# A change to a kernel

A Trainium2 kernel in raw Bass. Each change is traced through the code before it is run; then its result is given, and at the end why.

## The inputs

From the reference program:

~~~python
D_MODEL = 1024
BATCH = 1
SEQ = 512
DEPTH = 1
MEM_TOKENS = 256
D_FF = 2816
NORM_EPS = 1e-6
GDN_HEADS = 4
GDN_HEAD_DIM = 128
GDN_WIDTH = GDN_HEADS * GDN_HEAD_DIM
GDN_CONV = 4
GDN_CHUNK = 64
MOBA_HEADS = 4
MOBA_HEAD_DIM = 64
MOBA_WIDTH = MOBA_HEADS * MOBA_HEAD_DIM
MOBA_BLOCK = 256
MOBA_TOPK = 3
MOBA_Q_BLOCK = 128
MEM_HEADS = 4
MEM_HEAD_DIM = 64
MEM_WIDTH = MEM_HEADS * MEM_HEAD_DIM
D_MIX = GDN_WIDTH + MOBA_WIDTH + MEM_WIDTH
IN_SPLITS = (GDN_WIDTH, GDN_WIDTH, GDN_WIDTH, GDN_WIDTH, GDN_HEADS, GDN_HEADS,
             MOBA_WIDTH, MOBA_WIDTH, MOBA_WIDTH, MEM_WIDTH)
kernel_name = "hymba_gdn_moba_macaron_layer"
_drawn_inputs = setup_inputs
def setup_inputs(seed: int = 0) -> dict:
    key = jax.random.key(seed)
    ks = jax.random.split(key, 24)
    f32 = jnp.float32
    L = DEPTH
    d_in = sum(IN_SPLITS)
    def dense(k, fan_in, fan_out):
        return jax.random.normal(k, (L, fan_in, fan_out), f32) * fan_in ** -0.5
    def gain(k, n):
        return 1.0 + 0.02 * jax.random.normal(k, (L, n), f32)
    dt = jnp.exp(jax.random.uniform(ks[8], (L, GDN_HEADS), f32, math.log(1e-3), math.log(1e-1)))
    return {
        "x": jax.random.normal(ks[0], (BATCH, SEQ, D_MODEL), f32),
        "mem": jax.random.normal(ks[1], (BATCH, MEM_TOKENS, D_MODEL), f32),
        "ffn1_norm": gain(ks[2], D_MODEL),
        "ffn1_w_gate": dense(ks[3], D_MODEL, D_FF),
        "ffn1_w_up": dense(ks[4], D_MODEL, D_FF),
        "ffn1_w_down": dense(ks[5], D_FF, D_MODEL),
        "mix_norm": gain(ks[6], D_MODEL),
        "w_in": dense(ks[7], D_MODEL, d_in),
        "gdn_conv_w": jax.random.normal(ks[9], (L, GDN_CONV, 3 * GDN_WIDTH), f32) * GDN_CONV ** -0.5,
        "gdn_a_log": jnp.log(jax.random.uniform(ks[10], (L, GDN_HEADS), f32, 1.0, 16.0)),
        "gdn_dt_bias": dt + jnp.log(-jnp.expm1(-dt)),
        "gdn_out_norm": gain(ks[11], GDN_HEAD_DIM),
        "moba_q_norm": gain(ks[12], MOBA_HEAD_DIM),
        "moba_k_norm": gain(ks[13], MOBA_HEAD_DIM),
        "mem_norm": gain(ks[14], D_MODEL),
        "w_mem_kv": dense(ks[15], D_MODEL, 2 * MEM_WIDTH),
        "mem_q_norm": gain(ks[16], MEM_HEAD_DIM),
        "mem_k_norm": gain(ks[17], MEM_HEAD_DIM),
        "w_out": dense(ks[18], D_MIX, D_MODEL),
        "ffn2_norm": gain(ks[19], D_MODEL),
        "ffn2_w_gate": dense(ks[20], D_MODEL, D_FF),
        "ffn2_w_up": dense(ks[21], D_MODEL, D_FF),
        "ffn2_w_down": dense(ks[22], D_FF, D_MODEL),
    }
def setup_inputs(seed=0):
    import zlib
    import numpy as np
    out = dict(_drawn_inputs(seed))
    spreads = {}
    factors = {'ffn1_norm': 5.773,
     'mix_norm': 4.022,
     'gdn_out_norm': 20.352,
     'moba_q_norm': 196.241,
     'moba_k_norm': 144.86,
     'mem_norm': 32.981,
     'mem_q_norm': 27.458,
     'mem_k_norm': 33.616,
     'ffn2_norm': 34.517}
    for name, (base, spread) in spreads.items():
        noise = np.random.default_rng([zlib.crc32(name.encode()), seed]).standard_normal(out[name].shape)
        drawn = base * np.exp(spread * noise) if base else spread * noise
        out[name] = __import__('jax').numpy.asarray(drawn.astype(out[name].dtype))
    for name, factor in factors.items():
        out[name] = (out[name] * factor).astype(out[name].dtype)
    return out
~~~

## The kernel

This version passes the check below. Parts that the changes do not touch are left out, as marked.

~~~python
from contextlib import ExitStack
import concourse.bass as bass
from concourse import mybir
F32 = mybir.dt.float32
F32R = mybir.dt.float32r
ALU = mybir.AluOpType
ACT = mybir.ActivationFunctionType
AX = mybir.AxisListType
P = 128
T = 512
NC_ = T // P
D = 1024
KD = D // P
M = 256
MC = M // P
FG = 2816 // 256
H = 4
DH = 64
EPS = 1e-6
SCALE = DH ** -0.5
LEVELS = 7
SLOPES = [2.0 ** (-8.0 * (h + 1) / H) for h in range(H)]
# ... lines 23 to 48 left out
C_ID, C_UP, C_ONE, C_NEG, C_LEV = 0, P, 2 * P, 3 * P, 4 * P
# ... lines 50 to 62 left out
def build(nc, stream, fast_stream, x_in, mem_in, ab_in, small_in, const_in, out):
    with ExitStack() as ctx:
# ... lines 65 to 68 left out
        def place(name, shape, dt=F32, at=None):
# ... lines 70 to 99 left out
        ratt, _, _ = place("ratt", [P, 6, NC_, 2])
# ... lines 101 to 106 left out
        rowmax, _, _ = place("rowmax", [P, 4])
        negmax, _, _ = place("negmax", [P, 4])
# ... lines 109 to 117 left out
        mv, _, _ = place("mv", [P, NC_, M])
        ck, _, _ = place("ck", [P, 2, M])
        cv, _, _ = place("cv", [P, MC, M])
# ... lines 121 to 143 left out
        mem_prob = [place(f"mem_prob{i}", [P, M], at=(spare if i < 2 else xt_at + two + one) + i % 2 * M * 4)[0]
# ... lines 145 to 157 left out
        memx, _, nxt = place("memx", [P, KD, M], at=kt_at)
        memhi, _, nxt = place("memhi", [P, KD, M], F32R, at=nxt)
        memlo, _, nxt = place("memlo", [P, KD, M], F32R, at=nxt)
        memsq, _, _ = place("memsq", [P, KD, M], at=cq_at)
        warm, _, _ = place("warm", [P, T], F32R, at=mid)
        msum, _, _ = place("msum", [P, M], at=at_at + 3 * M * 4)
        p6_at = nxt2
        mksq, _, nxt2 = place("mksq", [P, 2, M], at=nxt2)
        ck_rows, _, _ = place("ck_rows", [P, MC, M], at=spare)
# ... lines 167 to 185 left out
        psum = [ctx.enter_context(nc.psum_tensor(f"bank{i}", [P, T], F32)) for i in range(8)]
        ident, upper = cst[:, C_ID:C_ID + P], cst[:, C_UP:C_UP + P]
        ones, negmask = cst[:, C_ONE:C_ONE + P], cst[:, C_NEG:C_NEG + P]
# ... lines 189 to 191 left out
        def over_heads(ap):
            return ap.unsqueeze(1).broadcast_to([P, H, DH])
# ... lines 194 to 200 left out
        def product(q, r):
            return slice(M + P * r + DH * q, M + P * r + DH * q + DH)
        def y_out(j, q):
            return slice(P * j + DH * q, P * j + DH * q + DH)
        def s_out(j, q):
            return slice(M + P * j + DH * q, M + P * j + DH * q + DH)
        def step(bank):
            return psum[bank][:, M:T].rearrange("p (j q t) -> p j q t", j=2, q=2)
# ... lines 209 to 264 left out
        dve_chain = sem("dve_chain")
# ... lines 266 to 285 left out
        gates_ready, rqk_ready, ratt_ready = sem("gates_ready"), sem("rqk_ready"), sem("ratt_ready")
# ... lines 287 to 295 left out
        s_ps, nm_ready, exp_done, pr_ready, pt_ps, pt_sb, pv_done, yb_hi, yb_lo = (
            sem(n) for n in ("s_ps", "nm_ready", "exp_done", "pr_ready", "pt_ps", "pt_sb", "pv_done",
# ... lines 298 to 321 left out
        SCORE_BANKS, TURN_BANKS = (2, 3), (7, 0)
# ... lines 323 to 401 left out
        def _(pool):
# ... lines 403 to 440 left out
            def masks(pair, l):
# ... lines 442 to 449 left out
                mask = level(l).unsqueeze(1).broadcast_to([P, 2 * H, DH])
# ... lines 451 to 477 left out
        def _(act):
# ... lines 479 to 504 left out
            def x_high(stage, gain, d):
                A.activation(x_hi[stage][:, d, :], x[:, d, :], ACT.Copy, scale=col(gain + d)).then_inc(a_hi, 1)
# ... lines 507 to 524 left out
            A.activation(gain_qk[:, 0:1], col(S_MQ), ACT.Copy, scale=col(S_MK)).then_inc(gain_ready, 1)
            A.activation(gain_qk[:, 1:2], col(S_CQ), ACT.Copy, scale=col(S_CK)).then_inc(gain_ready, 1)
            for i in range(2):
                act.wait_ge(mem_sems[i], 16)
                for k in range(4 * i, 4 * i + 4):
                    A.activation(memhi[:, k, :], memx[:, k, :], ACT.Copy, scale=col(S_GMEM + k)).then_inc(mem_hi, 1)
# ... lines 531 to 543 left out
            for c in range(MC):
                A.activation(ck_rows[:, c, :], psum[4 + c][:, 0:M], ACT.Copy).then_inc(ck_raw, 1)
                A.activation(mksq[:, c, :], psum[4 + c][:, 0:M], ACT.Square).then_inc(ck_sq, 1)
# ... lines 547 to 678 left out
                t_high(f, T_4)
                pieces_high(f, 0, 5, 3)
                hidden_high(f, 2)
            ffn_start(0)
            ffn_bodies(0)
            weight_hi(U_IN)
            def qk_square(q):
                act.wait_ge(qkv_ready, q + 1)
                if q == 4:
                    act.wait_ge(qk_turned, 1)
                A.activation(sqk[:, q % 4, :], qkv[:, q, :], ACT.Square).then_inc(sqk_ready, 1)
            def qk_row_copy(g):
                act.wait_ge(qk_rows, g + 1)
                A.activation(sqk[:, 0, :], psum[6][:], ACT.Copy).then_inc(qk_row_sb, 1)
            x_parts(1, S_GM, lambda d: act.wait_ge(x_added, KD * (FG - 1) + d + 1))
            weight_hi(U_IN + 1)
            for n in range(6):
                if n != 1:
                    weight_hi(U_IN + n + 2)
                if n == 0:
                    sqrt(1, NC_)
                    sqrt(2, MC)
                    sqrt(3, 4 * MC)
                for q in (2 * n, 2 * n + 1):
                    act.wait_ge(conv_done, q + 1)
                    A.activation(qkv[:, q, :], psum[CONV_BANKS[q % 2]][:], ACT.Silu).then_inc(qkv_ready, 1)
                    if q == 1:
                        weight_hi(U_IN + 3)
                    if q < 4:
                        qk_square(q)
                    elif q == 5:
                        qk_row_copy(0)
                    elif q == 7:
                        for t in (5, 6, 7, 4):
                            qk_square(t)
                    elif q == 9:
                        qk_row_copy(1)
            def square(i):
                src = (cq, mq, mk)[i // 2][:, i % 2, :]
                act.wait_ge(p_evac, 16 + i + 1)
                if i >= 4:
                    act.wait_ge(sqa_used, i - 3)
                A.activation(sqa[:, i % 4, :], src, ACT.Square).then_inc(sqa_ready, 1)
            def att_row_copy():
                act.wait_ge(att_summed, 1)
                A.activation(sqa[:, 2, :], psum[7][:], ACT.Copy).then_inc(att_row_sb, 1)
            def prep_decay(c):
                g = PREP_BANKS[c][0]
                act.wait_ge(dpre, c + 1)
                A.activation(decs[c][:], decs[c][:], ACT.Exp).then_inc(dexp, 1)
                A.activation(heads(g), heads(g), ACT.Exp).then_inc(eg_ready, 1)
            def prep_keys(c):
                act.wait_ge(prep_ps[3], c + 1)
                for h in range(H):
                    A.activation(kt[:, c, h, :], heads(PREP_BANKS[c][1])[:, h, :], ACT.Copy,
                                 scale=gcol(G_ET, h, c)).then_inc(kt_ready, 1)
            def prep_values(c):
                act.wait_ge(prep_ps[4], c + 1)
                for h in range(H):
                    A.activation(qkv[:, 8 + h, c * P:(c + 1) * P], heads(PREP_BANKS[c][2])[:, h, :],
                                 ACT.Copy, scale=gcol(G_IRK, h, c)).then_inc(bv_ready, 1)
            def level_copy(pair, l):
                act.wait_ge(y_ps, n_y(pair, l) + 1)
                if l < LAST:
                    for e in range(2):
                        A.activation(ty[pair][:, :, M + P * e:M + P * (e + 1)],
                                     psum[Y_BANKS[e]][:, 0:M].rearrange("p (j t) -> p j t", j=2),
                                     ACT.Copy).then_inc(y_sb, 1)
                    A.activation(ty[pair][:, :, 0:M], psum[T_BANK][:, :].rearrange("p (j t) -> p j t", j=2),
                                 ACT.Copy).then_inc(y_sb, 1)
                else:
                    y = ty[pair][half[1], :, :].rearrange("p j t -> p (j t)")[:, 0:T]
                    A.activation(y, psum[Y_BANKS[0]][half[1], :], ACT.Copy).then_inc(y_sb, 1)
                    for r in reversed(half):
                        A.activation(xt[r, 2 * pair:2 * pair + 2, :, r], pairs_of(T_BANK)[r, :, :, :],
                                     ACT.Copy).then_inc(y_sb, 1)
            def mem_weights(p, e):
                c, t = divmod(p, 2)
                a = 2 * p + e
                act.wait_ge(nm_ready, a + 1)
# ... lines 759 to 765 stand in the diff
                A.activation(mem_ptr[:], psum[TURN_BANKS[0]][:, :].rearrange("p (e b t) -> p e b t", e=2, b=MC),
                             ACT.Copy).then_inc(pt_sb, 1)
            def weights(p, e):
                c, t = divmod(p, 2)
                w = P * (c + 1)
                a = 2 * (NM + p) + e
                act.wait_ge(nm_ready, a + 1)
                act.wait_ge(pr_ready, a - 3)
                A.activation(prob[a % 4][:, 0:w], prob[a % 4][:, 0:w], ACT.Exp, bias=negmax[:, a % 4:a % 4 + 1],
                             scale=SLOPES[2 * t + e], accum_out=rowsum[:, a % 4:a % 4 + 1]).then_inc(exp_done, 1)
            def copy_both(p):
                n = p // 2 + 1
                act.wait_ge(pt_ps, n_turn(p) + 1)
                A.activation(ptr[p % 2][:, :, 0:n, :], psum[TURN_BANKS[0]][:, 0:2 * n * P].rearrange(
                    "p (e b t) -> p e b t", e=2, b=n), ACT.Copy).then_inc(pt_sb, 1)
            def copy(p, e):
                n = p // 2 + 1
                act.wait_ge(pt_ps, n_turn(p) + e + 1)
                A.activation(ptr[p % 2][:, e, 0:n, :], heads(TURN_BANKS[e])[:, 0:n, :], ACT.Copy).then_inc(pt_sb, 1)
            def result(p):
                c, t = divmod(p, 2)
                act.wait_ge(pv_done, NM + p + 1)
                A.activation(ahi[:, 4 + t, c * P:(c + 1) * P], psum[TURN_BANKS[0]][:, 0:P], ACT.Copy).then_inc(yb_hi, 1)
            def mem_result(t):
                act.wait_ge(ym_ready, NM)
                A.activation(ahi[:, 6 + t, :], cq[:, t, :], ACT.Copy).then_inc(ym_hi, 1)
            def scan_v(c):
                act.wait_ge(v_ps, c + 1)
                if c >= 1:
                    act.wait_ge(o_ps, c)
                A.activation(vsb[:], heads(SCAN_BANK), ACT.Copy).then_inc(v_sb, 1)
            def o_row_copy():
                act.wait_ge(o_rows, NC_ - 1)
                act.wait_ge(s_upd, 4 * (NC_ - 1))
                act.wait_ge(o_ps, NC_ - 1)
                A.activation(state[:, 0, 0:NC_ - 1, :], heads(STAT_BANK)[:, 0:NC_ - 1, :], ACT.Copy).then_inc(o_row_sb, 1)
            def silu_z(t):
                act.wait_ge(p_evac, 22 + t + 1)
                A.activation(z[:, t, :], z[:, t, :], ACT.Silu).then_inc(z_ready, 1)
            def scan_o(c):
                act.wait_ge(o_ps, c + 1)
                A.activation(qkv[:, 0:H, c * P:(c + 1) * P], heads(O_BANKS[c]), ACT.Copy).then_inc(o_sb, 1)
                A.activation(qkv[:, H:2 * H, c * P:(c + 1) * P], heads(O_BANKS[c]), ACT.Square).then_inc(o_sb, 1)
            sqrt(4, 32)
            weight_hi(U_IN + 8)
            act.wait_ge(g_dve, 1)
            A.activation(gate(G_EXP), gate(G_NEG), ACT.Exp).then_inc(g_act, 1)
            A.activation(gate(G_EB), gate(G_B), ACT.Exp, scale=-1.0).then_inc(g_act, 1)
            A.activation(rowmax[:], small[:, S_ALOG:S_ALOG + H], ACT.Exp).then_inc(g_act, 1)
            act.wait_ge(g_dve, 2)
            A.activation(gate(G_LN), gate(G_EXP), ACT.Ln).then_inc(g_act, 1)
            A.activation(gate(G_LB), gate(G_EB), ACT.Ln).then_inc(g_act, 1)
            act.wait_ge(rqk_ready, 1)
            act.wait_ge(g_act, 4)
            A.activation(gates[:, G_GK, :], rqk[:, H:2 * H, :].rearrange("p h c -> p (h c)"),
                         ACT.Ln).then_inc(g_act, 1)
            square(0)
            square(1)
            act.wait_ge(g_dve, 4)
            A.activation(gate(G_EG, 3), gate(G_GC, 3), ACT.Exp).then_inc(g_act, 1)
            weight_hi(U_IN + 9)
            weight_hi(U_IN + 10)
            sqrt(5, 16, 32)
            mem_weights(0, 0)
            act.wait_ge(gates_ready, 1)
            prep_decay(0)
            mem_weights(0, 1)
            prep_keys(0)
            square(2)
            square(3)
            prep_values(0)
            prep_decay(1)
            weight_hi(U_IN + 11)
            mem_weights(1, 0)
            mem_weights(1, 1)
            square(4)
            square(5)
            prep_keys(1)
            prep_values(1)
            att_row_copy()
            weight_hi(U_OUT)
            A.activation(pairs_pick[:], cst[:, C_PICK + 4:C_PICK + 8].unsqueeze(2).broadcast_to([P, 4, DH]),
# ... lines 848 to 952 left out
        def _(dve):
            V = nc.vector
            links = [0]
            def link(ins):
                links[0] += 1
                ins.then_inc(dve_chain, 1)
                dve.wait_ge(dve_chain, links[0])
            def mean(n, src, dst, scale):
                V.tensor_scalar(dst, src, scale, EPS, ALU.mult, ALU.add).then_inc(mean_ready, 1)
                dve.wait_ge(mean_ready, n + 1)
            def rsqrt(n, width, dst, done, c0=0):
# ... lines 964 to 969 left out
                V.scalar_tensor_tensor(out=dst, in0=t, scalar=1.5, in1=i0, op0=ALU.add,
# ... lines 971 to 976 left out
            def sum_tiles(sq, done):
                link(V.tensor_tensor(sq[:, 0:4, :], sq[:, 0:4, :], sq[:, 4:8, :], ALU.add))
                link(V.tensor_tensor(sq[:, 0:2, :], sq[:, 0:2, :], sq[:, 2:4, :], ALU.add))
                V.tensor_tensor(sq[:, 0, :], sq[:, 0, :], sq[:, 1, :], ALU.add).then_inc(done, 1)
# ... lines 981 to 991 left out
            def x_stat_wide(stage, n):
# ... lines 993 to 995 left out
                link(V.tensor_tensor(sq[:, 0:4, :], sq[:, 0:4, :], sq[:, 4:8, :], ALU.add))
# ... lines 997 to 999 left out
                link(V.tensor_tensor(sq[:, 0:2, :], sq[:, 0:2, :], sq[:, 2:4, :], ALU.add))
# ... lines 1001 to 1006 left out
                link(V.tensor_tensor(wide, sq[:, 0, :], sq[:, 1, :], ALU.add))
# ... lines 1008 to 1019 left out
                V.scalar_tensor_tensor(out=rbc[:], in0=total, scalar=1.5, in1=sq[:, 5, :], op0=ALU.add,
# ... lines 1021 to 1043 left out
            def mem_fold():
                dve.wait_ge(mem_sq, 1)
                link(V.tensor_tensor(memsq[:, 0:4, :], memsq[:, 0:4, :], memsq[:, 4:8, :], ALU.add))
            def mem_sums():
                link(V.tensor_tensor(memsq[:, 0:2, :], memsq[:, 0:2, :], memsq[:, 2:4, :], ALU.add))
                V.tensor_tensor(msum[:, :], memsq[:, 0, :], memsq[:, 1, :], ALU.add).then_inc(mem_sum, 1)
            def mem_norms():
# ... lines 1051 to 1057 left out
                by_head = rmem[:, 0:2, :].unsqueeze(3).broadcast_to([P, 2, MC, H])
# ... lines 1059 to 1065 left out
            def ck_scale():
                dve.wait_ge(ck_raw, MC)
                rows = ck_rows[:].rearrange("p c (h d) -> p (c h) d", h=H)
                V.tensor_tensor(rows, rows, rmk[:].rearrange("p c h -> p (c h)").unsqueeze(2).broadcast_to(
# ... lines 1070 to 1128 left out
            def first_sums(f, i, g):
# ... lines 1130 to 1136 left out
                link(V.tensor_tensor(s_[:, 0:2 * PIECE], r[:, PIECE:3 * PIECE], r[:, 2 * PIECE:4 * PIECE], ALU.add))
            def other_sums(f, i, g):
                r, s_ = raw_of(f, g), sums[f][g]
                V.tensor_tensor(s_[:, 2 * PIECE:3 * PIECE], s_[:, 0:PIECE], r[:, 3 * PIECE:4 * PIECE],
                                ALU.add).then_inc(s_ready, 1)
                dve.wait_ge(s_ready, 4 * (FAST * f + i) + 2 * g + 1)
                V.tensor_tensor(s_[:, 3 * PIECE:4 * PIECE], s_[:, 2 * PIECE:3 * PIECE], r[:, 0:PIECE],
                                ALU.add).then_inc(s_ready, 1)
# ... lines 1145 to 1155 left out
            def combine(f, i, g):
# ... lines 1157 to 1161 left out
                V.tensor_tensor(xb[:, HALF:T], yb[:, HALF:T], p6[:, g, :], ALU.add).then_inc(c22_done, 1)
            def fix(f, i, g):
# ... lines 1164 to 1167 left out
                V.tensor_tensor(yb[:, HALF:T], yb[:, HALF:T], u2[:, g, :], ALU.add).then_inc(y_fixed, 1)
# ... lines 1169 to 1182 left out
            def ffn_add(before, d):
                dve.wait_ge(down_done, before + (d + 1))
                V.scalar_tensor_tensor(out=x[:, d, :], in0=psum[4 + d % 4][:], scalar=0.5, in1=x[:, d, :],
                                       op0=ALU.mult, op1=ALU.add).then_inc(x_added, 1)
            def ffn(f):
# ... lines 1188 to 1196 left out
                if f == 0:
# ... lines 1198 to 1200 left out
                    for c in range(MC):
                        V.tensor_copy(cv[:, c, :], psum[4 + c][:, M:2 * M]).then_inc(cv_raw, 1)
                    link(V.tensor_reduce(rmk[:].rearrange("p c h -> p (c h)"),
                                         mksq[:].rearrange("p c (h d) -> p (c h) d", h=H), AX.X, ALU.add))
# ... lines 1205 to 1299 left out
            def conv(q):
# ... lines 1301 to 1306 left out
                for j in (1, 2):
                    link(V.scalar_tensor_tensor(out=o, in0=i[:, j:j + T], scalar=col(w + j), in1=o,
                                                op0=ALU.mult, op1=ALU.add))
                V.scalar_tensor_tensor(out=o, in0=i[:, 3:3 + T], scalar=col(w + 3), in1=o,
                                       op0=ALU.mult, op1=ALU.add).then_inc(conv_done, 1)
# ... lines 1312 to 1314 left out
            for q in range(12):
# ... lines 1316 to 1322 left out
                conv(q)
                if q == 9:
                    dve.wait_ge(qk_turned, 1)
                    V.tensor_scalar(token_sums(msq_[:, 0:16]), turned_sums, 1.0, EPS, ALU.mult,
                                    ALU.add).then_inc(qk_read, 1)
            def mv_evacuate(c):
                q = 12 + c
                tile = psum[in_bank(q)]
                dve.wait_ge(p_done, q + 1)
                V.tensor_scalar(mv[:, c, :], tile[:, 0:M], rtm[:, 1, c:c + 1], None, ALU.mult).then_inc(dve_chain, 1)
                V.scalar_tensor_tensor(out=gate_hc(G_A)[:, :, c], in0=tile[:, M:M + H], scalar=rtm[:, 1, c:c + 1],
                                       in1=small[:, S_DT:S_DT + H], op0=ALU.mult, op1=ALU.add).then_inc(dve_chain, 1)
                V.tensor_scalar(gate_hc(G_B)[:, :, c], tile[:, M + H:MV], rtm[:, 1, c:c + 1], None,
                                ALU.mult).then_inc(p_evac, 1)
                links[0] += 2
            dve.wait_ge(qk_turned, 2)
            dve.wait_ge(qk_read, 1)
            mean(4, turned_sums, token_sums(msq_[:, 16:32]), 1.0)
            def split_columns(src, values):
                link(V.tensor_copy(column_parts[:, 0, :], src))
                return V.tensor_tensor(column_parts[:, 1, :], values, column_parts[:, 0, :].bitcast(F32), ALU.subtract)
            def spread_blocks(turned_rows, c0):
                rows = turned_rows.rearrange("p (s t) -> p s t", s=2).unsqueeze(1).broadcast_to([P, H, 2, DH])
                own = cst[:, c0:c0 + 4].unsqueeze(2).unsqueeze(3).broadcast_to([P, H, 2, DH])
                return V.tensor_tensor(blocks.rearrange("p (h s) t -> p h s t", s=2), rows, own, ALU.mult)
            def decay_blocks():
                dve.wait_ge(g_pe, 2)
                spread_blocks(psum[6][:, P:2 * P], C_BLK).then_inc(g_dve, 1)
            def mk_blocks():
                dve.wait_ge(mkbc_ps, 1)
                spread_blocks(psum[0][:, 0:P], C_BLK + 4).then_inc(mk_ready, 1)
            V.memset(columns_[:], 0.0).then_inc(dve_chain, 1)
            links[0] += 1
            mv_evacuate(0)
            mv_evacuate(1)
            dve.wait_ge(dve_chain, links[0])
            dve.wait_ge(conv_done, 12)
            rsqrt(4, 32, rqk[:].rearrange("p t c -> p (t c)"), rqk_ready)
            mv_evacuate(2)
            mv_evacuate(3)
            dve.wait_ge(p_evac, 16)
            dve.wait_ge(dve_chain, links[0])
            V.scalar_tensor_tensor(out=gate(G_NEG), in0=gate(G_A), scalar=-1.0, in1=gate(G_A), op0=ALU.mult,
                                   op1=ALU.min).then_inc(g_dve, 1)
            dve.wait_ge(g_act, 1)
            V.tensor_scalar(gate(G_EXP), gate(G_EXP), 1.0, None, ALU.add).then_inc(dve_chain, 1)
            links[0] += 1
            dve.wait_ge(g_act, 2)
            link(V.tensor_scalar(gate(G_EB), gate(G_EB), 1.0, None, ALU.add))
            V.reciprocal(gate(G_BETA), gate(G_EB)).then_inc(g_dve, 1)
            evacuate(16, cq[:, 0, :])
            dve.wait_ge(g_act, 4)
            link(V.scalar_tensor_tensor(out=gate(G_LN), in0=gate(G_A), scalar=0.0, in1=gate(G_LN), op0=ALU.max,
                                        op1=ALU.add))
            V.scalar_tensor_tensor(out=gate_hc(G_G), in0=gate_hc(G_LN), scalar=-1.0,
                                   in1=rowmax[:].unsqueeze(2).broadcast_to([P, H, NC_]), op0=ALU.mult,
                                   op1=ALU.mult).then_inc(g_dve, 1)
            dve.wait_ge(g_pe, 1)
            link(V.tensor_copy(gates[:, G_GC:G_GC + 2, :], psum[6][:, 64:96].rearrange("p (n m) -> p n m", n=2)))
            V.tensor_copy(picks[:], cst[:, C_PICK:C_PICK + 4])
            split_columns(psum[6][:, 64:80], psum[6][:, 64:80])
            V.tensor_tensor(gate(G_GT), gate(G_GL), gate(G_GC), ALU.subtract).then_inc(g_dve, 1)
            evacuate(17, cq[:, 1, :])
            dve.wait_ge(g_act, 7)
            link(V.scalar_tensor_tensor(out=gate(G_GK), in0=gate(G_GK), scalar=-2.0, in1=gate(G_GC), op0=ALU.mult,
                                        op1=ALU.add))
            link(V.tensor_tensor(gate(G_GK), gate(G_GK), gate(G_LB), ALU.add))
            rq = rqk[:, 0:H, :].rearrange("p h c -> p (h c)")
            rk = rqk[:, H:2 * H, :].rearrange("p h c -> p (h c)")
            link(V.tensor_tensor(gates[:, G_RKB, :], rk, gates[:, G_BETA, :], ALU.mult))
            link(V.tensor_scalar(gate(G_SR), gate(G_EG), -1.0, None, ALU.mult))
            link(V.tensor_tensor(gates[:, G_IRK, :], rk, msq_[:, 16:32], ALU.mult))
            link(V.tensor_tensor(gates[:, G_ET, :], rk, gates[:, G_ET, :], ALU.mult))
            link(V.tensor_tensor(gates[:, G_ET, :], gates[:, G_RKB, :], gates[:, G_ET, :], ALU.mult))
            V.tensor_scalar(rq, rq, float(P) ** -0.5, None, ALU.mult).then_inc(gates_ready, 1)
            def mem_norm():
                dve.wait_ge(sqa_used, 2)
                mean(5, psum[7][:, 32:48], msq_[:, 32:48], 1.0 / DH)
                decay_blocks()
                rsqrt(5, 16, ratt[:, 4:6, :, :].rearrange("p t c e -> p (t c e)"), dve_chain, 32)
# ... lines 1403 to 1409 stand in the diff
                     msq_[:, 0:32].rearrange("p (j c e) -> p j c e", j=4, c=NC_), 1.0 / DH)
            def qk_norm_end():
                rsqrt(6, 32, ratt[:, 0:4, :, :].rearrange("p t c e -> p (t c e)"), dve_chain)
                links[0] += 1
                dve.wait_ge(dve_chain, links[0])
                keys = ratt[:, 2:4, :, :].rearrange("p t c e -> p (t c e)")
                split_columns(keys, keys)
                for h in range(H):
                    r = ratt[:, h // 2, :, h % 2]
                    V.tensor_scalar(r, r, SCALE / SLOPES[h], None, ALU.mult).then_inc(ratt_ready, 1)
            def mk_scale(t):
                dve.wait_ge(mkbc_ps, t + 2)
                V.scalar_tensor_tensor(out=mk[:, t, :], in0=psum[0][:], scalar=gain_qk[:, 0:1],
                                       in1=mk[:, t, :], op0=ALU.mult, op1=ALU.mult).then_inc(mk_ready, 1)
            def prep_decay(c):
                dve.wait_ge(prep_ps[0], c + 1)
                if 1 <= c <= 2:
                    dve.wait_ge(at_ready, 2 * c)
                    dve.wait_ge(pt_ready, c)
                for h in range(H):
                    i = V.scalar_tensor_tensor(out=decs[c][:, h, :], in0=heads(PREP_BANKS[c][0])[:, h, :],
                                               scalar=gcol(G_GK, h, c), in1=negmask, op0=ALU.subtract, op1=ALU.add)
                i.then_inc(dpre, 1)
            def prep(c):
                kb = PREP_BANKS[c][1]
                dve.wait_ge(dexp, c + 1)
                if c >= 2:
                    dve.wait_ge(b_ready, n_b(1, 0))
                    dve.wait_ge(y_ps, n_y(0, LAST) + 1)
                dve.wait_ge(prep_ps[1], c + 1)
                V.tensor_tensor(at_[half[0], c % 2, :, :], heads(kb)[half[0], :, :], decs[c][half[0], :, :],
                                ALU.mult).then_inc(at_ready, 1)
                V.tensor_tensor(at_[half[1], c % 2, :, 0:DH], heads(kb)[half[1], :, half[1]],
                                decs[c][half[1], :, half[1]], ALU.mult).then_inc(at_ready, 1)
            def prep_scores(c):
                qb = PREP_BANKS[c][2]
                dve.wait_ge(dexp, c + 1)
                dve.wait_ge(prep_ps[2], c + 1)
                if c >= 2:
                    dve.wait_ge(xyx_ps, n_y(0, LAST) + 1)
                V.tensor_tensor(pt[:, c, :, :], heads(qb), decs[c][:], ALU.mult).then_inc(pt_ready, 1)
            def prep_query(c):
                gb = PREP_BANKS[c][0]
                dve.wait_ge(prep_ps[2], c + 1)
                dve.wait_ge(eg_ready, c + 1)
                V.tensor_tensor(qkv[:, 0:H, c * P:(c + 1) * P], qkv[:, 0:H, c * P:(c + 1) * P], heads(gb),
                                ALU.mult).then_inc(qe_ready, 1)
            def level_zero(pair):
                dve.wait_ge(bt_ps, pair + 1)
                V.tensor_tensor(xn[pair][:].rearrange("p j h t -> p (j h) t"),
                                cst[:, C_IDC:C_IDC + DH].unsqueeze(1).broadcast_to([P, 2 * H, DH]),
                                psum[Y_BANKS[0]][:, :].rearrange("p (m t) -> p m t", m=2 * H),
                                ALU.subtract).then_inc(x_upd, 2)
            def level_update(pair, l):
                dve.wait_ge(xyx_ps, n_y(pair, l) + 1)
                if l < LAST:
                    dve.wait_ge(x_upd, n_x(pair, l))
                    for e in range(2):
                        x_e = xn[pair][:, :, e::2, :]
                        V.tensor_tensor(x_e, x_e, step(Y_BANKS[e]), ALU.subtract).then_inc(x_upd, 1)
                else:
                    V.tensor_scalar(xt[half[0], 2 * pair:2 * pair + 2, :, half[1]],
                                    pairs_of(Y_BANKS[0])[half[0], :, :, :], -1.0, None, ALU.mult).then_inc(x_upd, 2)
            def mem_max(p, e):
# ... lines 1474 to 1483 stand in the diff
                rel = cst[:, C_REL + T - w:C_REL + T]
                a = 2 * (NM + p) + e
                m4 = slice(a % 4, a % 4 + 1)
                dve.wait_ge(s_ps, a + 1)
                if p >= 2:
                    dve.wait_ge(pt_ps, n_turn(p - 2) + (e + 1 if p >= 6 else 1))
                link(V.scalar_tensor_tensor(out=prob[a % 4][:, 0:w], in0=psum[SCORE_BANKS[e]][:, 0:w],
                                            scalar=ratt[:, t, c, e:e + 1], in1=rel, op0=ALU.mult, op1=ALU.add))
                link(V.tensor_reduce(rowmax[:, m4], prob[a % 4][:, 0:w], AX.X, ALU.max))
                V.tensor_scalar(negmax[:, m4], rowmax[:, m4], -SLOPES[2 * t + e], None, ALU.mult).then_inc(nm_ready, 1)
            def scaled(a, tile):
                m4 = slice(a % 4, a % 4 + 1)
                dve.wait_ge(exp_done, a + 1)
                link(V.reciprocal(rowinv[:, m4], rowsum[:, m4]))
                V.tensor_scalar(tile, tile, rowinv[:, m4], None, ALU.mult).then_inc(pr_ready, 1)
            def mem_scale(p, e):
                a = 2 * p + e
                scaled(a, mem_prob[a % 4][:, :])
            def scale(p, e):
                a = 2 * (NM + p) + e
                scaled(a, prob[a % 4][:, 0:P * (p // 2 + 1)])
            def mem_out(p):
                c, t = divmod(p, 2)
                dve.wait_ge(pv_done, p + 1)
                V.tensor_copy(cq[:, t, c * P:(c + 1) * P], psum[TURN_BANKS[0]][:, 0:P]).then_inc(ym_ready, 1)
            def result_low(p):
                c, t = divmod(p, 2)
                dve.wait_ge(yb_hi, p + 1)
                V.tensor_tensor(alo[:, 4 + t, c * P:(c + 1) * P], psum[TURN_BANKS[0]][:, 0:P],
                                ahi[:, 4 + t, c * P:(c + 1) * P].bitcast(F32), ALU.subtract).then_inc(yb_lo, 1)
            def mem_low_part(t):
                dve.wait_ge(ym_hi, t + 1)
                V.tensor_tensor(alo[:, 6 + t, :], cq[:, t, :], ahi[:, 6 + t, :].bitcast(F32),
                                ALU.subtract).then_inc(ym_lo, 1)
            def scan_r(c):
                dve.wait_ge(ks_ps, c)
                if c >= 2:
                    dve.wait_ge(v_ps, c)
                for h in range(H):
                    V.scalar_tensor_tensor(out=rsb[:, h, :], in0=heads(SCAN_BANK)[:, h, :], scalar=gcol(G_SR, h, c),
                                           in1=qkv[:, 8 + h, c * P:(c + 1) * P], op0=ALU.mult,
                                           op1=ALU.add).then_inc(r_sb, 1)
            def scan_s(c):
                dve.wait_ge(kv_ps, c + 1)
                if c == 0:
                    V.tensor_copy(state[:, 1, :, :], heads(SCAN_BANK)).then_inc(s_upd, 4)
                else:
                    dve.wait_ge(s_upd, 4 * c)
                    for h in range(H):
                        V.scalar_tensor_tensor(out=state[:, (c + 1) % 2, h, :], in0=state[:, c % 2, h, :],
                                               scalar=gcol(G_EGL, h, c), in1=heads(SCAN_BANK)[:, h, :],
                                               op0=ALU.mult, op1=ALU.add).then_inc(s_upd, 1)
            evacuate(18, mq[:, 0, :])
            mem_norm()
            prep_decay(0)
            evacuate(19, mq[:, 1, :])
            mem_max(0, 0)
            prep(0)
            prep_scores(0)
            prep_query(0)
            mem_max(0, 1)
            evacuate(20, mk[:, 0, :])
            prep_decay(1)
            prep(1)
            mem_max(1, 0)
            mem_max(1, 1)
            prep_scores(1)
            evacuate(21, mk[:, 1, :])
            prep_query(1)
            mem_scale(0, 0)
            mem_scale(0, 1)
            mem_scale(1, 0)
            mem_scale(1, 1)
            mem_max(2, 0)
            qk_norm()
            level_zero(0)
            mem_max(2, 1)
            evacuate(22, z[:, 0, :])
            evacuate(23, z[:, 1, :])
            level_update(0, 1)
# ... lines 1564 to 1615 left out
            scale(0, 0)
            mem_out(7)
            scale(0, 1)
# ... lines 1619 to 1621 left out
            scale(1, 0)
            scale(1, 1)
# ... lines 1624 to 1628 left out
            scale(2, 0)
# ... lines 1630 to 1632 left out
            scale(2, 1)
            level_update(1, 2)
            scan_r(1)
            scale(3, 0)
            row_max(4, 0)
            level_update(1, 3)
            scale(3, 1)
# ... lines 1640 to 1647 left out
            scale(4, 0)
            scale(4, 1)
            scale(5, 0)
# ... lines 1651 to 1654 left out
            scale(5, 1)
            scale(6, 0)
# ... lines 1657 to 1659 left out
            scale(6, 1)
# ... lines 1661 to 1665 left out
            scale(7, 0)
            scan_r(3)
            scale(7, 1)
# ... lines 1669 to 1679 left out
            V.tensor_tensor(gates[:, 0:8, :], gates[:, G_GC:G_GC + 1, :].broadcast_to([P, 8, 16]),
                            rq.unsqueeze(1).broadcast_to([P, 8, 16]), ALU.mult).then_inc(ro_ready, 1)
# ... lines 1682 to 1697 left out
            for d in range(KD):
                dve.wait_ge(wo_ps, d + 1)
                V.tensor_tensor(x[:, d, :], x[:, d, :], psum[4 + d % 4][:], ALU.add).then_inc(xo_added, 1)
# ... lines 1701 to 1708 left out
        def _(pe):
# ... lines 1710 to 1740 left out
            def x_spread(stage):
                pe.wait_ge(rtm_ready, 1)
                for c in range(NC_):
                    i = spread(STAT_BANKS[stage][1], c * P, rtm[:, stage, c:c + 1].broadcast_to([P, P]))
                i.then_inc(rbc_ps, 1)
            def mem_keys_values():
                for k in range(KD):
# ... lines 1748 to 1755 left out
                    for c in range(MC):
                        i = split_product(psum[4 + c][:], wparts(U_MEM + k // 4, k % 4, 0, 2 * M, 2 * M),
# ... lines 1758 to 1766 left out
            def ck_turn():
                pe.wait_ge(rmk_ready, 2)
                pe.wait_ge(r_ready, 2)
                for j in range(2):
                    for c in range(MC):
                        i = E.transpose(psum[CK_BANK][:, j * M + c * P:j * M + (c + 1) * P],
# ... lines 1773 to 2002 left out
            def mk_turn():
                pe.wait_ge(ratt_ready, 2)
                pe.wait_ge(p_evac, 23)
                E.transpose(psum[0][:, 0:P], columns_[:], ident).then_inc(mkbc_ps, 1)
            def block_decay(c):
# ... lines 2008 to 2012 left out
                E.matmul(psum[PREP_BANKS[c][0]][:], picks[:, c:c + 1].broadcast_to([P, P]), blocks,
                         start=True, stop=True).then_inc(prep_ps[0], 1)
            def prep_decay(c):
# ... lines 2016 to 2019 left out
                for h in range(H):
                    i = E.matmul(heads(PREP_BANKS[c][0])[:, h, :], gcol(G_G, h, c).broadcast_to([P, P]), upper,
# ... lines 2022 to 2068 left out
            def level_first(pair, l):
# ... lines 2070 to 2075 left out
                if l < LAST:
# ... lines 2077 to 2083 left out
                    for j in range(2):
                        for q in range(2):
                            i = E.transpose(psum[T_BANK][:, M * j + P * q:M * j + P * q + P],
# ... lines 2087 to 2115 left out
            def mem_scores(p):
# ... lines 2117 to 2124 left out
                for e in range(2):
                    E.matmul(psum[SCORE_BANKS[e]][:, 0:M], cq[half[e], t, cs], ck[half[e], t, :], start=True,
# ... lines 2127 to 2148 left out
            def scores(p):
# ... lines 2150 to 2154 left out
                for e in range(2):
                    if p == 0:
                        pe.wait_ge(exp_done, 2 * NM - 1 + e)
                    else:
                        pe.wait_ge(nm_ready, 2 * (NM + p) - 1 + e)
                    E.matmul(psum[SCORE_BANKS[e]][:, 0:w], mq[half[e], t, cs], mk[half[e], t, 0:w], start=True,
# ... lines 2161 to 2432 left out
            for c in range(NC_):
                for h in range(H):
                    rows = slice(32 * h, 32 * h + 32)
                    pick = 32 * h + h * NC_ + c
                    i = E.matmul(psum[h][:, c * P:(c + 1) * P], ident[rows, pick:pick + 1].broadcast_to([32, P]),
# ... lines 2438 to 2463 left out
    row = i % DH
# ... lines 2465 to 2482 left out
def kernel(**inputs):
# ... lines 2484 to 2512 left out
    units = [both[:, 0], both[:, 1]] + [w_kv[DH * 8 * i:DH * 8 * (i + 1)].reshape(4, P, 2 * M).transpose(1, 0, 2).reshape(P, 8 * M)
# ... lines 2514 to 2520 left out
    small = np.concatenate(
# ... lines 2522 to 2524 left out
        + [np.broadcast_to(a[n], (P, H)) for n in ("gdn_a_log", "gdn_dt_bias")], axis=1)
    fast = [x for n in ("ffn1", "ffn2") for x in fast_units(*(a[f"{n}_w_{k}"][0] for k in ("gate", "up", "down")))]
    arrays = {
# ... lines 2528 to 2530 left out
        "mem_in": a["mem"][0].T.reshape(KD, P, M).transpose(1, 0, 2),
# ... lines 2532 to 2542 left out
~~~

## The check

Each version is built for the chip and then run in the instruction-level simulator with its race detector on. The run must end, and the outputs must be finite and agree with the reference within bounds. A version can fail by a data race, a semaphore race, a deadlock, NaN or inf, wrong values, a read of memory that it has not written, or a refusal by the build. The simulator fills memory that was never written with NaN and refuses most reads of bytes that still belong to an earlier tile.

## Change 1, to the kernel above

~~~diff
--- before.py
+++ after.py
@@ -759,7 +759,7 @@
                 if p >= 2:
                     act.wait_ge(pt_ps, p - 1)
                 A.activation(mem_prob[a % 4][:, :], psum[SCORE_BANKS[e]][:, 0:M], ACT.Exp,
-                             bias=negmax[:, a % 4:a % 4 + 1], scale=ratt[:, 4 + t, c, e:e + 1],
+                             bias=negmax[:, a % 4:a % 4 + 1], scale=-1.0,
                              accum_out=rowsum[:, a % 4:a % 4 + 1]).then_inc(exp_done, 1)
             def mem_copy(p):
                 act.wait_ge(pt_ps, p + 1)
@@ -1403,7 +1403,7 @@
                 links[0] += 1
                 dve.wait_ge(dve_chain, links[0])
                 r = ratt[:, 4:6, :, :].rearrange("p t c e -> p (t c e)")
-                V.tensor_scalar(r, r, SCALE, None, ALU.mult).then_inc(ratt_ready, 1)
+                V.tensor_scalar(r, r, -SCALE, None, ALU.mult).then_inc(ratt_ready, 1)
             def qk_norm():
                 dve.wait_ge(sqa_used, 3)
                 mean(6, psum[7][:].rearrange("p (c j t) -> p j c t", c=NC_, j=4)[:, :, :, 0:2],
@@ -1474,10 +1474,13 @@
                 c, t = divmod(p, 2)
                 a = 2 * p + e
                 m4 = slice(a % 4, a % 4 + 1)
+                scores_ = psum[SCORE_BANKS[e]][:, 0:M]
                 dve.wait_ge(s_ps, a + 1)
-                link(V.tensor_reduce(rowmax[:, m4], psum[SCORE_BANKS[e]][:, 0:M], AX.X, ALU.max))
-                V.tensor_scalar(negmax[:, m4], rowmax[:, m4], ratt[:, 4 + t, c, e:e + 1], -1.0, ALU.mult,
-                                ALU.mult).then_inc(nm_ready, 1)
+                if a == 0:
+                    dve.wait_ge(ratt_ready, 1)
+                V.tensor_tensor_reduce(out=scores_, in0=scores_, in1=negmask[:, P - 1:P].broadcast_to([P, M]),
+                                       scale=ratt[:, 4 + t, c, e:e + 1], scalar=3e38, op0=ALU.add, op1=ALU.min,
+                                       accum_out=negmax[:, m4]).then_inc(nm_ready, 1)
             def row_max(p, e):
                 c, t = divmod(p, 2)
                 w = P * (c + 1)
~~~

### Trace

1. The diff by hunk.
   - `mem_weights`: the `Exp` from `psum[SCORE_BANKS[e]][:, 0:M]` into `mem_prob[a % 4]` takes `scale=-1.0` instead of `ratt[:, 4 + t, c, e:e + 1]`. Its bias stays `negmax[:, a % 4]`.
   - `mem_norm`: `ratt[:, 4:6]` is multiplied by `-SCALE` instead of `SCALE`. `ratt_ready` still rises by 1.
   - `mem_max`: the linked max reduce and the negmax multiply become one `tensor_tensor_reduce`. It writes back into PSUM bank 2 or 3, columns 0 to 255, and puts its accumulator in `negmax[:, m4]`. It adds `dve.wait_ge(ratt_ready, 1)` for a = 0, reads `negmask[:, P - 1:P]`, and drops one `dve_chain` increment and wait as well as the `rowmax` write.

2. Does the algebra hold? Let r be the reciprocal norm and s a raw score. Before, negmax = -max(s)·SCALE·r and the exponent was s·SCALE·r + negmax. Now ratt = -SCALE·r, and the bank holds (s + m)·ratt, where m is the mask column. With m = 0 the bank holds -SCALE·r·s. The minimum over 256 columns is -SCALE·r·max(s), since r is a positive reciprocal root. The Exp forms -1·(-SCALE·r·s) + negmax, which is the same exponent. The start value 3e38 is finite in fp32 and above any such score, so it never wins the minimum.

3. Is m zero on all 128 partitions? For c = 2 and 3, `prep_decay` on the Vector queue adds `negmask` to a tile whose free axis comes from `gcol(G_G, h, c).broadcast_to([P, P])` against `upper`. That makes columns the later time and partitions the key. `prep` uses rows `half[0]` against all columns and rows `half[1]` only against columns `half[1]`, which is the upper triangle. `prep_scores` uses the same `decs` for `pt`, where a query also sees its own key, so the diagonal stays unmasked. Column 127 satisfies partition ≤ column for partitions 0 to 127, including 127 itself. Every value is 0 by this use. The constant's construction is left out, but its role fixes it.

4. Has the mask been loaded? `prep_decay(0)` stands before `mem_max(0, 0)` on the same queue and already reads the whole of `negmask`. The read of one column adds no new source, and nothing printed writes `cst`.

5. Are the operands legal? in0 is PSUM fp32 and in1 is SBUF fp32, so only one tensor input comes from PSUM, as the Trainium skill's PSUM page requires. The output is fp32, a 4-byte type, so the narrow-write trap does not apply. `scale` is a [P, 1] fp32 pointer scalar in SBUF, starting at partition 0. The Trainium skill's vector page permits pointer scalars in general but does not say whether this instruction takes one as its scale. in1 is a [P, 1] slice broadcast to [P, 256] with step 0, and `by_head` and `own` show stepped broadcasts in the same engine's inputs. All operands start at partition 0, so no pair of quadrants differs. The scale's legality stays a residual risk.

6. In-place output: in0 and out are the same 256 columns in the same order. Each element is read before its own result is written, and a PSUM operand excludes the two-port mode that splits a tensor in halves. No shifted overlap exists.

7. Who else touches the bank between write and Exp? For a = 0, PE fills bank 2 and raises `s_ps` to 1. Vector waits `s_ps` ≥ 1, rewrites, then increments `nm_ready` to 1. ACT waits `nm_ready` ≥ 1 in `act.wait_ge(nm_ready, a + 1)` and then reads. For a = 3, bank 3, the values are 4 and 4. For the last memory pair, p = 7, a = 15, they are 16 and 16. The next writer is PE: `scores(0)` waits `exp_done` ≥ 2·NM - 1 + e, that is 15 and 16 for NM = 8, and each Exp follows the Vector write through `nm_ready`. The waits in `mem_scores` are left out, but the old Exp already read this bank last, so the fence that protected that read also covers a write ordered before it.

8. Could `nm_ready` be met before the accumulator lands? The increment sits on the instruction itself, and the Trainium skill's PSUM page states that engine-attached updates fire at completion. The accumulator read belongs to that instruction. For each a there is still exactly one `nm_ready` increment, so the count of 16 at the start of the `row_max` series is unchanged.

9. Does Vector read `ratt` too early? The old code had a linked reduce between the last ratt write and its use. Now `mem_norm` increments `ratt_ready` to 1 and `mem_max(0, 0)` waits for 1 before reading. The printed increments before it are this single one. `qk_norm_end` adds four later, and a ≥ 1 comes after the wait on the same queue. `mk_turn` still waits for 2, which only the later ones can raise. The semaphore count is sound.

10. Which order went with the dropped link? Its wait made earlier Vector work complete. Trips a = 0 to 3 are followed by `prep`, `prep_scores`, evacuations and `mem_scale`. `prep` waits `dexp`, `mem_scale` waits `exp_done`, and `mean` and `rsqrt` carry their own waits. `mem_max(2, 0)` precedes `qk_norm`, which waits `sqa_used` and then its own mean. `links[0]` is counted by `link` itself, so one fewer increment matches one fewer in the target. No printed reader loses its producer's wait.

11. Slot reuse of `negmax`: a = 4 writes column 0, read by the Exp of a = 0. `mem_scale(0, 0)` waits `exp_done` ≥ 1 before `mem_max(2, 0)` on the Vector queue. Closed. `rowmax` loses the mem writes. Its alog values were consumed for `G_G` earlier, and `row_max` writes a column with a link before reading it.

12. Other readers of `ratt[:, 4:6]` with the new sign: the printed uses are only the two in the diff. `row_max` uses t = 0 or 1, `qk_norm_end` uses 0:4, and `split_columns` uses 2:4. Rounding changes only by one fp32 multiply per score, with the maximum now exactly cancelled by its bias.

13. Weighing: signs, start value, mask column, counts and bank handover all agree. The riskiest new access is the in-place Vector write of the score bank, closed by `act.wait_ge(nm_ready, a + 1)` and the `exp_done` waits before PE refills. The only remaining doubt is build acceptance of a pointer `scale`. The forecast is a pass.

Verdict before the run: it passes the check (chance of passing: 77 in 100).

### Result

The version passed the check. It also gave the right result on a Trainium2 chip.

## Why change 1 passed

A near version failed with a data race:

~~~text
RaceCondition: Single-core race (core 0)
READ(ratt_65) without proper synchronization with prior op WRITE(ratt_65) which is DVE instruction #485, but this READ is only synchronized with DVE instructions through #484.
Prior Instruction I-3312 : DVE TensorScalarPtr wait:S[dve_chain]>=140 out=[dt.float32@ratt_65_set+32:[[48, 128], [1, 16]]] in=[dt.float32@ratt_65_set+32:[[48, 128], [1, 16]], -0.125] op0=AluOpType.mult reverse0=False op1=AluOpType.bypass reverse1=False apply_transpose=False is_tensor_scalar_addr=False is_scalar_tensor_tensor=False is_tensor_tensor_scan=False negate_second_output=False  update:S[ratt_ready]++1
[cut]
~~~

From that version to this one:

~~~diff
--- before.py
+++ after.py
@@ -1477,4 +1477,6 @@
                 scores_ = psum[SCORE_BANKS[e]][:, 0:M]
                 dve.wait_ge(s_ps, a + 1)
+                if a == 0:
+                    dve.wait_ge(ratt_ready, 1)
                 V.tensor_tensor_reduce(out=scores_, in0=scores_, in1=negmask[:, P - 1:P].broadcast_to([P, M]),
                                        scale=ratt[:, 4 + t, c, e:e + 1], scalar=3e38, op0=ALU.add, op1=ALU.min,
~~~

The weak place is the first read of `ratt[:, 4 + t, c, e:e + 1]` in `mem_max(0, 0)`. `mem_norm` writes it last with `V.tensor_scalar(r, r, -SCALE, None, ALU.mult).then_inc(ratt_ready, 1)`, and nothing waits there.

The passing kernel before the change was covered by its own chain. It issued `link(V.tensor_reduce(...))` before the negmax multiply that read `ratt`, and `link` waits on `dve_chain`. That reduce did not read `ratt`. The merged instruction reads `ratt` at once, so that cover is gone.

The near version differs only in lacking the wait. Its message names READ(ratt_65) against DVE instruction #485, the multiply by -0.125, with synchronization only through #484. The reader is not named in the printed part, but the only line added stands directly before the merged instruction, the first printed reader after the multiply, and the run then passes. Here `if a == 0: dve.wait_ge(ratt_ready, 1)` supplies the order. The multiply is the only printed increment that can have raised the count to 1 by then, since `qk_norm_end` comes later on the same queue. Later trips stand behind the same wait.

The rule comes from the message, and from the Trainium skill's vector page: the DRAIN does not make a same-engine read-after-write safe, and a [P, 1] scalar operand can be read stale.

The bank rewrite is ordered before the Exp by `act.wait_ge(nm_ready, a + 1)`.

The trace in hindsight. Step 9 decided it: it saw that the linked reduce had stood between the last `ratt` write and its use, and closed the gap with the wait for `ratt_ready` of 1, the line the near version lacks. Step 13 ranked the in-place bank write as riskier, but the near run broke at `ratt`.

The result settles the doubt of step 5, whether a [P, 1] pointer is accepted as `scale`, and agrees with the zero mask column that step 3 inferred while the constant's construction was left out. Step 7 rested partly on the omitted waits of `mem_scores`; step 8 assumed that the accumulator lands before the attached increment. The passing run and the right chip result agree with both.

To carry over. When two linked Vector instructions are merged into one, check every operand that only the second one read: the removed chain wait may have been what ordered an earlier Vector write of a [P, 1] scalar before its read.
